# A change to a kernel

A Trainium2 kernel in Tile. Each change is traced through the code before it is run; then its result is given, and at the end why.

## The inputs

From the reference program:

~~~python
D_MODEL = 1024
BATCH = 1
SEQ = 256
DEPTH = 2
HEAD_DIM = 64
A_WIDTH = D_MODEL // 2
A_HEADS = A_WIDTH // HEAD_DIM
DILATED_BRANCHES = ((128, 1), (512, 4), (2048, 16))
BLOCK = 128
B_WIDTH = D_MODEL // 2
B_GROUPS = 4
B_GROUP_CH = B_WIDTH // B_GROUPS
CHUNK = 128
C_WIDTH = D_MODEL // 2
CONV_WIDTH = 31
D_WIDTH = D_MODEL // 2
D_HEADS = D_WIDTH // HEAD_DIM
N_BUCKETS = 32
MAX_DISTANCE = 2048
N_GROUPS = 4
EXPERTS_PER_GROUP = 4
N_EXPERTS = N_GROUPS * EXPERTS_PER_GROUP
EXPERT_TOP_K = 2
D_EXPERT = D_MODEL // 2
EPS = 1e-6
NEG = -1e30
N_EVEN = (DEPTH + 1) // 2
N_ODD = DEPTH // 2
DEPTH_2 = 1
GRID_W = 64
D_A = D_MODEL
A_BLOCKS = 16
A_BW = D_A // A_BLOCKS
CONV_W = 4
RG_C = 8.0
N_HEADS = 16
D_B = N_HEADS * HEAD_DIM
WIN_R = 8
WIN_C = 16
IN_SPLITS = (D_A, D_A, D_B, D_B, D_B, D_B, D_MODEL, D_MODEL)
IN_COLS = sum(IN_SPLITS)
_drawn_inputs = setup_inputs
def setup_inputs(seed=0):
    out = dict(first_inputs(seed))
    for name, value in second_inputs(seed + 1).items():
        if name != "x":
            out[name + "_2"] = value
    return out
def setup_inputs(seed=0):
    import zlib
    import numpy as np
    out = dict(_drawn_inputs(seed))
    spreads = {}
    factors = {'ev_gmlp_ln_g': 3.842,
     'ev_gmlp_ln_b': 8.0,
     'ev_b_s': 2.827,
     'od_b_dw': 7.937,
     'od_conv_ln_g': 2.678,
     'od_conv_ln_b': 8.0,
     'moe_b_group': 8.0,
     'moe_b_router': 8.0,
     'g_pre_2': 3.391,
     'b_r_f_2': 50.764,
     'b_i_f_2': 29.635,
     'b_r_b_2': 59.419,
     'b_i_b_2': 29.833,
     'rpb_2': 8.0,
     'g_final_2': 8.53,
     'conv_b_2': 4.234}
    for name, (base, spread) in spreads.items():
        noise = np.random.default_rng([zlib.crc32(name.encode()), seed]).standard_normal(out[name].shape)
        drawn = base * np.exp(spread * noise) if base else spread * noise
        out[name] = __import__('jax').numpy.asarray(drawn.astype(out[name].dtype))
    for name, factor in factors.items():
        out[name] = (out[name] * factor).astype(out[name].dtype)
    return out
~~~

## The kernel

This version passes the check below. Parts that the changes do not touch are left out, as marked.

~~~python
import math
from contextlib import ExitStack
import numpy as np
import concourse.bass as bass
import concourse.tile as tile
from concourse import mybir
from concourse._compat import with_exitstack
F32 = mybir.dt.float32
F32R = mybir.dt.float32r
BF = mybir.dt.bfloat16
I32 = mybir.dt.int32
AF = mybir.ActivationFunctionType
OP = mybir.AluOpType
AX = mybir.AxisListType
THREE = {mybir.EngineType.PE, mybir.EngineType.DVE, mybir.EngineType.Activation}
PSUM = bass.MemoryType.PSUM
P = 128
D = 1024
NT = 256
KD = D // P
EPS = 1e-6
NEG = -1e30
RING = 12
RING2 = 4
RINGM = 4
RINGX = 1
LAST = 11
# ... lines 28 to 32 left out
TAPS = 5
TAPS2 = 6
TAPSV = 4
LRU = 2
FB = 2
FC = 2
FD = 1
WARM1 = 0
GA = {2: (0, 4), 3: (4, 8), **{e: (2 * (e % 4), 2 * (e % 4) + 2) for e in range(4, 12)}}
PAIR = [("b2_z", t) for t in range(4, 8)]
W = (0, 0, 8, 0, 0, 0, 0)
QKA = (0, 1, 2, 3)
SQD = ((1, 1),)
TRB = "BD"
WARM2 = 0
F1 = 2
PIN = 7
# ... lines 50 to 52 left out
WL = 3
F2 = 0
DVS = (0, 2, 2, 2, 2, 2, 2, 2, 2, 2, 2, 2, 2, 2, 2, 2)
def _t5_bucket(dist):
    d = np.maximum(dist, 1).astype(np.float32)
    large = 16 + (np.log(d / 16) / np.log(2048 / 16) * 16).astype(np.int32)
    return np.where(dist < 16, dist, np.minimum(large, 31)).astype(np.int32)
def _ada(w, first=range(8)):
    n = w.shape[1] // 256
    order = [*first, *range(12, 20), *range(8, 12), *range(20, 24)] if n == 24 else range(n)
    return w.reshape(KD, P, n, 256).transpose(2, 1, 0, 3)[list(order)]
def _ws(w):
    k, n = w.shape[0] // P, w.shape[1] // 256
    return w.reshape(k, P, n, 2, P).transpose(2, 1, 3, 0, 4)
def _ts(w):
    n = w.shape[1] // 512
    return w.reshape(2, 4, P, n, 512).transpose(3, 0, 2, 1, 4).reshape(2 * n, P, 4, 512)
def _col(v):
    return v.reshape(-1, P).T
COLS = {}
# ... lines 73 to 80 left out
NCOLS = _at
def _layout(i):
    A = {}
# ... lines 84 to 144 left out
def model(ctx: ExitStack, tc: tile.TileContext, A, out, stop=None):
    nc = tc.nc
    V, S, T, G = nc.vector, nc.scalar, nc.tensor, nc.gpsimd
    cst = ctx.enter_context(tc.tile_pool(name="cst", bufs=1, reuse_waits="tile"))
    ringp = ctx.enter_context(tc.tile_pool(name="ring", bufs=RING2, reuse_waits="tile"))
    ps = ctx.enter_context(tc.tile_pool(name="ps", bufs=2, space=PSUM, reuse_waits="tile"))
    def bank(tag, name, shape=(P, 512), dt=F32):
        return ps.tile(list(shape), dt, name=name, tag=tag)
    plan, tiles = [], {}
    state = {"half": 0, "loaded": 0, "taken": 0, "freed": 0, "small": 0, "rings": ([], [], [], [])}
    pools = {}
    def flat(ap):
        return ap.rearrange("p a b -> p (a b)") if len(ap.shape) == 3 else (
            ap.rearrange("p a b c -> p (a b c)") if len(ap.shape) == 4 else ap)
    def rings(j):
        if j >= state["small"]:
            return [1]
        open_ = [g for g, n in ((2, "ringm"), (3, "ringx")) if any(a <= j < a + 96 for a in state["moe"]) and n in pools]
        return open_ + ([0] if j >= state["small"] - LAST else [0, 1])
    def load():
        while state["loaded"] < len(plan):
# ... lines 166 to 172 left out
            w = (ringb, ringp, pools.get("ringm"), pools.get("ringx"))[g].tile([P, 2048], F32, name="ring", tag="ring")
# ... lines 174 to 176 left out
    def take(*what):
        assert plan[state["taken"]][0] == what, (plan[state["taken"]][0], what)
        w = tiles.pop(state["taken"])
        state["taken"] += 1
        return w
    def free(n=1):
        state["freed"] += n
        load()
    def moe_plan(l):
        return [((f"moe{l}", e, t), A[f"moe{l}"][e, t]) for e in range(16) for t in range(6)]
    def some(n, a, b):
        return [((n, t), A[n][t]) for t in range(a, b)]
    L0 = [("ev_q", 0, 1, 1), ("ev_q", 1, 1, 1), ("ev_v", 0, 2, 2), ("ev_q", 2, 1, 1), ("ev_q", 3, 1, 1), ("ev_q", 4, 1, 1), ("ev_q", 5, 1, 1), ("ev_v", 2, 2, 2)]
    L1 = [("od_q", t, 1, n) for t, n in ((0, 1), (1, 1), (2, 1), (4, 1), (5, 0), (6, 1), (7, 1))] + [("od_v", 0, 2, 0), ("od_q", 3, 1, 0)]
    def mixed(parts, name, ahead=0):
        out, t = some(name, 8, 8 + ahead), 8 + ahead
        for n, a, step, fills in parts:
            out += some(n, a, a + step) + some(name, t, t + fills)
            t += fills
        return out + some(name, t, 24)
# ... lines 197 to 208 left out
    cols = cst.tile([P, NCOLS], F32, name="cols")
    nc.sync.dma_start(cols, A["cols"])
    def col(n, k=None):
        a, w = COLS[n]
        return cols[:, a:a + w] if k is None else cols[:, a + k:a + k + 1]
    x = [cst.tile([P, D], F32, name=f"x{t}") for t in range(2)]
    for t in range(2):
        nc.sync.dma_start(x[t], A["x"][t * P:(t + 1) * P])
    jp = cst.tile([P, P], F32, name="jp")
    G.iota(jp, pattern=[[1, P]], base=0, channel_multiplier=-1, allow_small_or_imprecise_dtypes=True)
    ident = cst.tile([P, P], F32, name="ident")
    V.tensor_scalar(ident, jp, 0.0, None, op0=OP.is_equal)
    eps = cst.tile([P, 1], F32, name="eps")
    V.memset(eps, EPS)
    ssq = cst.tile([P, 2, 2], F32, name="ssq")
    ssq2 = cst.tile([P, 2, 2], F32, name="ssq2")
    identr = cst.tile([P, P], F32R, name="identr")
    V.tensor_copy(identr, ident)
    identb = cst.tile([P, P], BF, name="identb")
    V.tensor_copy(identb, ident)
    tri = cst.tile([P, P], BF, name="tri")
    V.tensor_scalar(tri, jp, 0.0, None, op0=OP.is_gt)
    onesb = cst.tile([P, P], BF, name="onesb")
    V.memset(onesb, 1.0)
    iota64 = cst.tile([P, 64], F32, name="iota64")
    G.iota(iota64, pattern=[[1, 64]], base=1, channel_multiplier=0, allow_small_or_imprecise_dtypes=True)
    slot = cst.tile([P, 1], F32, name="slot")
    for h in range(2):
        G.iota(slot[64 * h:64 * h + 64], pattern=[[0, 1]], base=1, channel_multiplier=1, allow_small_or_imprecise_dtypes=True)
    w4 = cst.tile([P, 4], F32, name="w4")
    G.iota(w4, pattern=[[-1, 4]], base=4, channel_multiplier=0, allow_small_or_imprecise_dtypes=True)
    par = cst.tile([P, 2, 4], F32, name="par")
# ... lines 241 to 244 left out
    rbias = cst.tile([P, 2, 20], F32, name="rbias")
    sc_ = cst.tile([P, 16], F32, name="silu_c")
# ... lines 247 to 249 left out
    zc = cst.tile([P, KD, 39], F32, name="zc")
    V.memset(zc, 0.0)
    def use_c(ci):
        V.tensor_copy(zc[:, :, 7], sc_[:, 8 * ci:8 * ci + 8])
    use_c(0)
    sel8 = cst.tile([P, 8], F32, name="sel8")
    V.tensor_reduce(sel8, ident.rearrange("p (j n) -> p n j", j=4)[:, 0:8], axis=AX.X, op=OP.add)
    lam = cst.tile([P, 16], F32, name="lam")
    sn = cst.tile([P, 16], F32, name="sn")
    sp_ = cst.tile([P, 16], F32, name="sp_")
    sn2 = cst.tile([P, 16], F32, name="sn2")
    le = cst.tile([P, 16], F32, name="le")
# ... lines 262 to 278 left out
    def bcast(dst, src, by=G):
        n = dst.shape[0]
        by.dma_start(dst, bass.AP(tensor=src.tensor, offset=src.offset, ap=[[0, n], [1, src.shape[-1]]]))
    wk = ctx.enter_context(tc.tile_pool(name="wk", bufs=2, reuse_waits="tile"))
    adap = ctx.enter_context(tc.tile_pool(name="ada", bufs=1, reuse_waits="tile"))
    big = ExitStack()
    ctx.enter_context(big)
    ringb = big.enter_context(tc.tile_pool(name="ringb", bufs=RING - RING2, reuse_waits="tile"))
    load()
    fill = {"gen": iter(()), "tag": "A", "hook": lambda: None}
    def ada_rows(p, w, r, start=True, stop=True):
        for k in range(KD):
            j = k % 4
            T.matmul(p[32 * j:32 * j + 32, :256], zc[:, k, 7 - r:39 - r], w[:, k], start=start and k < 4, stop=stop and k >= 4,
                     skip_group_check=True)
    def ada(name, t0, cols, ends=()):
        tile_of = lambda t: take(name, t0 + t).rearrange("p (k n) -> p k n", k=KD)
        for n, done in cols:
            p = bank(fill["tag"][0], "ada")
            for t in range(n):
                ada_rows(p, tile_of(t), t, t == 0, t == n - 1)
                if t == n - 1:
                    e = adap.tile([P, 256], F32, name="e", tag="e")
# ... lines 302 to 311 left out
        for t, end in enumerate(ends):
# ... lines 313 to 316 left out
            e = adap.tile([P, 256], F32, name="e", tag="e")
# ... lines 318 to 325 left out
        def part(a, b, k):
            def done(p):
                n = a.shape[1]
                at = slice(k, k + n)
                V.tensor_tensor(pairs(b), p[:, 0:n // 2], pairs(col(bsh)[:, at]), op=OP.add)
                V.tensor_tensor(pairs(a), p[:, n // 2:n], pairs(col(bsc)[:, at]), op=OP.add)
                V.scalar_tensor_tensor(a, a, 1.0, col(g)[:, at], op0=OP.add, op1=OP.mult)
            return n_tiles(a), done
# ... lines 334 to 337 left out
    def ada_row(row):
        def to_row(t):
            def end(p, e):
                cs = slice(256 * t, 256 * t + 256)
                T.matmul(p, sel8[:, 0:1].to_broadcast([P, P]), e, start=True, stop=True)
                V.tensor_tensor(row[:, cs], p, row[:, cs], op=OP.add)
            return end
        return [to_row(t) for t in range(4)]
    def ada_dup(row):
        def to_row(t):
            def end(p, e):
                r, cs = slice(64 * (t // 2), 64 * (t // 2) + 64), slice(256 * (t % 2), 256 * (t % 2) + 256)
                T.matmul(p[r], sel8[:, 0:1].to_broadcast([P, 64]), e, start=True, stop=True)
                V.tensor_tensor(row[r, cs], p[r], row[r, cs], op=OP.add)
            return end
        return [to_row(t) for t in range(4)]
    def spread(row, c):
        for h in range(2):
            p = bank("A", "row")
            for k in range(4):
                T.matmul(p[:, k * P:k * P + P], c[:, 4 * h + k:4 * h + k + 1].to_broadcast([P, P]), ident, start=True, stop=True)
            S.activation(row[:, h * 512:h * 512 + 512], p, AF.Copy)
    def fill_with(name, t0, tag, cols, ends=()):
        fill["gen"], fill["tag"] = ada(name, t0, cols, ends), tag
    def some_fill(n=99):
        for _ in range(n):
            if next(fill["gen"], 1):
                break
    mod = {}
    for n in ("a1_0", "b1_0"):
        mod[n] = tuple(cst.tile([P, 4], F32, name=f"{n}_{h}") for h in range(2))
    for n in ("a2_0", "b2_0", "a1_1", "b1_1", "a2_1", "b2_1", "a_2", "b_2"):
        mod[n] = cst.tile([P, 8], F32, name=n)
    g1row = cst.tile([P, D], F32, name="g1row")
    g2dup = cst.tile([P, 512], F32, name="g2dup")
    lk = lambda: pools["lk"]
    def split(w):
        h = pools["hl"].tile([P, 1024], F32R, name="wh", tag="wh")
        if fill.get("dve") and (fill["dve"] > 1 or state["half"] % 2):
            V.tensor_copy(h, w)
        else:
            S.activation(h, w, AF.Copy)
        state["half"] += 1
        l = pools["hl"].tile([P, 1024], F32R, name="wl", tag="wl", bufs=WL)
        V.tensor_tensor(l, w, h.bitcast(F32), op=OP.subtract)
        return h, l
    def proj_ws(what, xh, xl, evac, yh=None, yl=None):
# ... lines 385 to 387 left out
        for c in range(2):
            if c and yh is not None:
                xh, xl = yh, yl
            h, l = parts[c]
# ... lines 392 to 399 left out
    def half_ts(name, t, p, kk, xh, xl, after=None):
        w = take(name, t)
        def products(q, ts):
            h, l = parts[q]
            for c in range(2):
                k = 4 * kk + 2 * q + c
                hk, lk = h[:, c * 512:c * 512 + 512], l[:, c * 512:c * 512 + 512]
                for t in ts:
                    n = slice(t * P, t * P + P)
                    T.matmul(p[t], xh[:, k, n], hk, start=k == 0, stop=False)
                    T.matmul(p[t], xl[:, k, n], hk, start=False, stop=False)
                    T.matmul(p[t], xh[:, k, n], lk, start=False, stop=k == KD - 1)
        parts = []
        for q in range(2):
            parts.append(split(w[:, q * 1024:q * 1024 + 1024]))
            fill["hook"]()
            if after is None:
                products(q, (0, 1))
        if after is not None:
            for t in range(2):
                for q in range(2):
# ... lines 421 to 423 left out
    def proj_ts(name, t0, xh, xl, evac):
        p = [bank("A", "pt0"), bank("A", "pt1")]
        for kk in range(2):
            half_ts(name, t0 + kk, p, kk, xh, xl)
        for t in range(2):
            evac(t, p[t])
    def rsqrt(dst, v, up=0):
        n = v.shape[1]
        i = wk.tile([P, n], I32, name="ri")
        t = wk.tile([P, n], F32, name="rt")
        vs = wk.tile([P, 3, n], F32, name="rv")
        s0 = up - 3
        V.tensor_scalar(i, v.bitcast(I32), 1, None, op0=OP.arith_shift_right)
        V.tensor_scalar(vs[:, 0], v, 4.0 ** -s0, None, op0=OP.mult)
# ... lines 438 to 447 left out
    def square(t, hh, to=None, src=None):
        j = wk.tile([P, 512], F32, name="junk", tag="junk", bufs=1)
        src = x[t][:, hh * 512:hh * 512 + 512] if src is None else src
        return S.activation(j, src, AF.Square, accum_out=(ssq if to is None else to)[:, t, hh:hh + 1])
    def norm_scale():
        ss = wk.tile([P, 2], F32, name="ss")
        rs = wk.tile([P, 2], F32, name="rs")
        V.scalar_tensor_tensor(ss, ssq[:, :, 0], D * EPS, ssq[:, :, 1], op0=OP.add, op1=OP.add)
        rsqrt(rs, ss, 5)
        return rs
    def to_hT(src, rs, a, b, xh, xl, on_act=(), between=None):
        at = lambda v, k: v[k // 4][:, k % 4:k % 4 + 1] if isinstance(v, tuple) else v[:, k:k + 1]
        dg = lk().tile([P, 2, P], F32, name="dg", bufs=1)
        for t in range(2):
            first = V.tensor_scalar(dg[:, t], ident, rs[:, t:t + 1], None, op0=OP.mult)
        if between:
            between()
        fs = {}
        def low(k):
            V.tensor_tensor(xl[:, k], fs[k], xh[:, k].bitcast(F32), op=OP.subtract)
        for k in range(KD):
# ... lines 469 to 474 left out
            fs[k] = lk().tile([P, NT], F32, name="hf")
# ... lines 476 to 484 left out
    def out_proj(name, oh, ol, between=None, midway=lambda: None):
        def ev(hh, t, p):
            tmp = lk().tile([P, 512], F32, name="t1", bufs=1)
            cs = slice(hh * 512, hh * 512 + 512)
            V.tensor_tensor(tmp, p, g1row[:, cs], op=OP.mult)
            V.tensor_tensor(x[t][:, cs], x[t][:, cs], tmp, op=OP.add)
            square(t, hh)
        if between is None:
            for hh in range(2):
                proj_ts(name, 2 * hh, oh, ol, lambda t, p, hh=hh: ev(hh, t, p))
                if hh == 0:
                    midway()
        else:
            p = [[bank(g, "pt0"), bank(g, "pt1")] for g in "AC"]
            between()
            for hh in range(2):
                half_ts(name, 2 * hh, p[hh], 0, oh, ol)
            for hh in range(2):
                half_ts(name, 2 * hh + 1, p[hh], 1, oh, ol)
                for t in range(2):
                    ev(hh, t, p[hh][t])
                if hh == 0:
                    midway()
    def moe_consts(l):
        a2, b2 = mod[f"a2_{l}"], mod[f"b2_{l}"]
        wr = cst.tile([P, KD, 20], F32, name="wr", tag="wr")
        lb = cst.tile([P, 20], F32, name="lb", tag="lb")
        nc.sync.dma_start(wr, A[f"rt{l}"])
        p = bank("A", "rbias")[:, :20]
        for k in range(KD):
            T.matmul(p, b2[:, k:k + 1].to_broadcast([P, P]), wr[:, k], start=k == 0, stop=k == KD - 1)
        V.tensor_tensor(lb, p, rbias[:, l], op=OP.add)
        V.tensor_tensor(wr, wr, a2[:, :, None].to_broadcast([P, KD, 20]), op=OP.mult)
        return wr, lb
# ... lines 519 to 537 left out
    def open_ring(l):
        pools["ringm"] = more_ring.enter_context(tc.tile_pool(name=f"ringm{l}", bufs=RINGM, side="right", reuse_waits="tile"))
        state["rings"][2].clear()
        load()
    def moe(l, wr, lb, pl, late):
        a2, b2 = mod[f"a2_{l}"], mod[f"b2_{l}"]
        with more_ring, tc.tile_pool(name=f"moe{l}", bufs=1, reuse_waits="tile") as mp, \
                tc.tile_pool(name=f"moew{l}", bufs=2, reuse_waits="tile") as mw, ExitStack() as order2, ExitStack() as order:
            order.enter_context(tc.manual_schedule(engines=THREE))
            if RINGX:
                pools["ringx"] = order2.enter_context(tc.tile_pool(name=f"ringx{l}", bufs=RINGX, reuse_waits="tile"))
                state["rings"][3].clear()
                load()
            sm = lambda shape, n, dt=F32: mp.tile([P] + shape, dt, name=n)
            th = mp.tile([P, 2, D], F32R, name="th")
            tl = mp.tile([P, 2, D], F32R, name="tl")
            xT = mw.tile([P, KD, NT], F32, name="xT", tag="xg")[:, 0:4]
            zerob = mw.tile([P, 512], BF, name="zerob", tag="yf", bufs=1)
            V.memset(zerob, 0.0)
            def warm(n):
                if n:
                    p = bank("A", "warm")
                    for _ in range(n):
                        T.matmul(p, zerob[:, :P], zerob, start=True, stop=True, skip_group_check=True)
# ... lines 562 to 574 left out
            def low(t):
                V.scalar_tensor_tensor(tl[:, t], x[t], rs[:, t:t + 1], th[:, t].bitcast(F32), op0=OP.mult, op1=OP.subtract)
# ... lines 577 to 592 left out
            def group():
                got["g"] = yield from top(lg[:, :, 0:4], "g")
            def experts():
                le = lg[:, :, 4:].rearrange("p t (g e) -> p t g e", g=4)
                m1, o1 = yield from top(le, "1", [4])
                e2 = sm([2, 4, 4], "e2")
                V.scalar_tensor_tensor(e2, o1, -3e38, le, op0=OP.mult, op1=OP.add)
                yield
                got["e"] = (m1, o1, *(yield from top(e2, "2", [4])))
            chains = [experts(), group()]
            while chains:
                chains = [c for c in chains if next(c, 1) is None]
            (gm, og), (m1, o1, mm2, o2) = got["g"], got["e"]
            se = sm([2, 4, 4], "se")
# ... lines 607 to 624 left out
            gw = sm([2], "gw")
            gc = sm([8], "gc")
            gates = sm([2, 16], "gates")
            def route_done():
# ... lines 629 to 647 left out
            def places(g):
                oh = mw.tile([P, 2, 4, 64], F32R, name="oh", bufs=1)
                for t in range(2):
                    V.tensor_tensor(oh[:, t], iota64[:, None, :].to_broadcast([P, 4, 64]),
                                    r[:, t, 4 * g:4 * g + 4, None].to_broadcast([P, 4, 64]), op=OP.is_equal)
                return oh
            def gather(oh, dst, ks, high_first=False):
                banks = [bank("A", "gat") for _ in range(len(ks) // 2)]
                parts = [(0, th), (0, tl), (1, th), (1, tl)]
                for ns in (((0, 1, 2), (3,)) if high_first else ((0, 1, 2, 3),)):
# ... lines 658 to 669 left out
            def slot_gates(g, oh):
                pg = bank("B", "pg")[:, :8].rearrange("p (i e) -> p i e", i=2)
                for i in range(2):
                    for t in range(2):
                        T.matmul(pg[:, i], oh[:, t, 2 * i:2 * i + 2].bitcast(F32), gates[:, t, 4 * g:4 * g + 4], start=t == 0, stop=t == 1)
                gs = mw.tile([P, 2, 4], F32, name="gs")
                V.tensor_tensor(gs, pg, par, op=OP.mult)
                V.tensor_reduce(gc[:, 2 * g:2 * g + 2], gs, axis=AX.X, op=OP.add)
            def oht_of(e, off):
                p = bank("B", "oht")[:, :256]
                for t in range(2):
                    T.matmul(p[:, t * P:t * P + P], rb[:, t, e:e + 1].to_broadcast([P, P]), identb, start=True, stop=True)
                o = mw.tile([P, NT], F32R, name="oht")
                V.tensor_scalar(o, p, off, None, op0=OP.is_equal)
                return o
            def up(e, w, xg, hh, midway=lambda: None):
                u0 = 64 * (e % 2)
                us, gs_ = slice(u0, u0 + 64), slice(64 - u0, 128 - u0)
                p = bank("A", "gu")[:, :256]
                wg = w[2 * hh].rearrange("p (k n) -> p k n", k=KD)
                wu = w[2 * hh + 1].rearrange("p (k n) -> p k n", k=KD)
                for k in range(KD):
                    T.matmul(p[gs_], xg[:, k], wg[:, k], start=k == 0, stop=k == KD - 1)
                    T.matmul(p[us], xg[:, k], wu[:, k], start=k == 0, stop=k == KD - 1)
                    if k == 3:
                        midway()
                return p
            def hidden(e, p, gate, tag=""):
                u0 = 64 * (e % 2)
                us, gs_ = slice(u0, u0 + 64), slice(64 - u0, 128 - u0)
                hs = mw.tile([P, 256], F32, name="hs", bufs=1)
                hd = mw.tile([P, 256], F32, name="hd", tag="hd" + tag, bufs=1 if tag else 2)
                S.activation(hs[us], p[gs_], AF.Silu)
                V.scalar_tensor_tensor(hd[us], hs[us], gate, p[us], op0=OP.mult, op1=OP.mult)
                return hd
            def turn(e, hd, ht, hh):
                us = slice(64 * (e % 2), 64 * (e % 2) + 64)
                pt = bank("B", "hidT")[:, :128].rearrange("p (c s) -> p c s", c=2)
                for c in range(2):
                    T.transpose(pt[:, c], hd[us, c * P:c * P + P], ident[us, us])
                V.tensor_copy(ht[:, 2 * hh:2 * hh + 2], pt)
            def down(y, w, ht, kk, cs=slice(0, 512)):
                for k in (2 * kk, 2 * kk + 1):
                    wd = w[4 + k // 2].rearrange("p (c h n) -> p c h n", c=2, h=2)
                    for h in range(2):
                        T.matmul(y[64 * h:64 * h + 64, cs], ht[:, k], wd[:, k % 2, h, cs], start=k == 0 and cs.start == 0, stop=k == 3,
                                 skip_group_check=cs != slice(0, 512))
            def gated(y, into=None, cs=slice(0, 512)):
                yf, Y = into or (mw.tile([P, 512], F32, name="yf", tag="yf", bufs=1), Yx)
                V.tensor_tensor(yf[:, cs], y[:, cs], g2dup[:, cs], op=OP.mult)
                for h in range(2):
                    a, b = slice(64 * h, 64 * h + 64), slice(64 - 64 * h, 128 - 64 * h)
                    S.activation(Y[a, h, cs], yf[a, cs], AF.Copy)
                    V.tensor_tensor(Y[b, h, cs], yf[a, cs], Y[a, h, cs].bitcast(F32), op=OP.subtract)
                return yf, Y
            def scatter(o, Y, cs=slice(0, 512)):
                for h in range(2):
                    for t in range(2):
                        T.matmul(z[t][h][:, cs], o[:, t * P:t * P + P], Y[:, h, cs], start=False, stop=True, skip_group_check=True)
            halves = (slice(0, 256), slice(256, 512))
            def finish(y, w, ht, o):
                into = None
                for cs in halves:
                    down(y, w, ht, 1, cs)
                    into = gated(y, into, cs)
                for cs in halves:
                    scatter(o, into[1], cs)
            def more_tokens(e, w, b, nv):
                if b < 3:
                    tc.mark_branch_hint_location(f"more{l}_{e}_{b + 1}", hint=nv > b, engines=[mybir.EngineType.PE])
                us = slice(64 * (e % 2), 64 * (e % 2) + 64)
                oe = mp.tile([P, 2, 2, 64], F32R, name="oe")
                re = mp.tile([P, 2], F32, name="re")
                V.tensor_scalar(re, r[:, :, e], -64.0 * b, None, op0=OP.add)
                for t in range(2):
                    V.tensor_tensor(oe[:, t], iota64[:, None, :].to_broadcast([P, 2, 64]),
                                    re[:, t:t + 1, None].to_broadcast([P, 2, 64]), op=OP.is_equal)
                off = mp.tile([P, 1], F32, name="off")
                V.tensor_scalar(off, slot, 64.0 * b, None, op0=OP.add)
                xe = mw.tile([P, KD, 64], F32, name="xe", tag="yf", bufs=1)
                for k4 in range(2):
                    pe = bank("A", "gat")
                    for k in range(4 * k4, 4 * k4 + 4):
                        ks, c0 = slice(k * P, k * P + P), P * (k % 4)
                        n = 0
                        for t in range(2):
                            for src in (th, tl):
                                T.matmul(pe[:, c0:c0 + P], src[:, t, ks], oe[:, t], start=n == 0, stop=n == 3)
                                n += 1
                    for k in range(4 * k4, 4 * k4 + 4):
                        c0 = P * (k % 4)
                        if k % 2:
                            S.activation(xe[:, k], pe[:, c0:c0 + 64], AF.Identity, scale=a2[:, k:k + 1], bias=b2[:, k:k + 1])
                        else:
                            V.tensor_scalar(xe[:, k], pe[:, c0:c0 + 64], a2[:, k:k + 1], b2[:, k:k + 1], op0=OP.mult, op1=OP.add)
                o = oht_of(e, off)
                pq = bank("B", "pq")[:, :1]
                for t in range(2):
                    T.matmul(pq, oe[:, t].bitcast(F32), gates[:, t, e:e + 1], start=t == 0, stop=t == 1)
                ge1 = mp.tile([P, 1], F32, name="ge1")
                V.tensor_copy(ge1, pq)
                ht = mw.tile([P, 4, 64], F32, name="ht")
                p0 = up(e, w, xe, 0)
                hd0 = hidden(e, p0, ge1[us], "x")
                p1 = up(e, w, xe, 1, lambda: turn(e, hd0, ht, 0))
                hd1 = hidden(e, p1, ge1[us], "x")
                y = bank("B", "y")
                for cs in halves:
                    down(y, w, ht, 0, cs)
                turn(e, hd1, ht, 1)
                finish(y, w, ht, o)
            def more(e, w, nv):
                def block(b):
                    with tc.If(nv > b - 1, label=f"more{l}_{e}" + (f"_{b}" if b > 1 else "")):
                        with tc.manual_schedule(engines=THREE):
                            more_tokens(e, w, b, nv)
                        if b < 3:
                            block(b + 1)
                block(1)
            def half(e, w, xg, hh, between=None):
                u0 = 64 * (e % 2)
                p = up(e, w, xg[:, :, 64 * (e % 4):64 * (e % 4) + 64], hh)
                free(2)
                if between:
                    between()
                return hidden(e, p, gc[u0:u0 + 64, e // 2:e // 2 + 1])
            xg = mw.tile([P, KD, 256], F32, name="xg", tag="xg")
            oh = places(0)
            xb = sm([16], "xb")
            V.tensor_scalar(xb, pr[:, 2], 64.0, None, op0=OP.is_gt)
            for c in (128.0, 192.0):
# ... lines 801 to 804 left out
            for k in (0, 4):
                gather(oh, xg, range(k, k + 4), True)
                some_fill(99 if k else FD)
                warm(W[5 + k // 4])
            route_done()
            nv = nc.values_load(xi[0:1, 0:1], min_val=0, max_val=3)
            tc.mark_branch_hint_location(f"more{l}_0", hint=nv > 0, engines=[mybir.EngineType.PE])
            w = [take(f"moe{l}", 0, t) for t in range(6)]
            hd0 = half(0, w, xg, 0, lambda: slot_gates(0, oh))
            z = [[bank("C", "z"), bank("C", "z")], [bank("D", "z"), bank("D", "z")]]
            for t in range(2):
                for h in range(2):
                    T.matmul(z[t][h], zerob[:, :P], zerob, start=True, stop=True, skip_group_check=True)
                    src = x[t][:, h * 512:h * 512 + 512]
                    if h:
                        S.activation(z[t][h], src, AF.Copy)
                    else:
                        V.tensor_copy(z[t][h], src)
            order.close()
            Yx = cst.tile([P, 2, 512], F32R, name="Y", tag="x0")
            for e in range(16):
                more(e, w, nv)
                with ExitStack() as part:
                    if e == 15:
                        if l == 1:
                            fg = x[1]
                            junk2 = mp.tile([P, 512], F32, name="junk2", tag="tl")
                        tail.enter_context(tc.manual_schedule(engines=THREE))
                    else:
                        part.enter_context(tc.manual_schedule(engines={mybir.EngineType.PE}))
                    ht = mw.tile([P, 4, 64], F32, name="ht")
                    turn(e, hd0, ht, 0)
                    if e < 15:
                        nv = nc.values_load(xi[0:1, e + 1:e + 2], min_val=0, max_val=3)
                        tc.mark_branch_hint_location(f"more{l}_{e + 1}", hint=nv > 0, engines=[mybir.EngineType.PE])
                    o = oht_of(e, slot)
                    if e == 15:
                        if l == 1:
                            spread(fg, col("fin"))
                    hd1 = half(e, w, xg, 1)
                    y = bank("B", "y")
                    for cs in halves if e == 15 else (slice(0, 512),):
                        down(y, w, ht, 0, cs)
                    turn(e, hd1, ht, 1)
                    if e in GA:
                        ks = GA[e]
                        if ks[0] == 0:
                            oh = places(e // 4 + 1)
                            xn = mw.tile([P, KD, 256], F32, name="xg", tag="xg")
                        for k in range(*ks, 2):
                            gather(oh, xn, range(k, k + 2))
                    if e == 15:
                        finish(y, w, ht, o)
                        free(2)
                        x[0] = cst.tile([P, D], F32, name="x0")
# ... lines 860 to 875 left out
                        break
                    down(y, w, ht, 1)
                    free(2)
                    Y = gated(y)[1]
                    w = [take(f"moe{l}", e + 1, t) for t in range(6)]
                    if e % 4 == 3:
                        xg = xn
                        slot_gates(e // 4 + 1, oh)
                    hd0 = half(e + 1, w, xg, 0)
                    scatter(o, Y)
        pools.pop("ringm")
        pools.pop("ringx", None)
        return sq
    tail = ExitStack()
    def behind(done):
        st = ExitStack()
        for i in done:
            st.enter_context(tc.issue_after(i.ins))
        return st
    early = ExitStack()
    a0 = early.enter_context(tc.tile_pool(name="a0", bufs=1, side="right", reuse_waits="tile"))
    with tc.tile_pool(name="act0", bufs=1, reuse_waits="tile") as pools["act"], \
            tc.tile_pool(name="lk0", bufs=2, reuse_waits="tile") as pools["lk"], tc.tile_pool(name="hl0", bufs=HL0, reuse_waits="tile") as pools["hl"]:
        bcast(g1row, A["drows"][0], nc.sync)
        relb = a0.tile([P, 8, 256], F32, name="relb")
        nc.sync.dma_start(relb, A["relb"])
        wst = a0.tile([P, 4, P], F32, name="wst")
        nc.sync.dma_start(wst, A["wst"])
        rows = a0.tile([P, 1536], F32, name="rows")
# ... lines 905 to 915 left out
        xh = pools["act"].tile([P, KD, NT], F32R, name="xh", tag="xh")
        xl = pools["act"].tile([P, KD, NT], F32R, name="xl", tag="xl")
        to_hT(x, rs, mod["a1_0"], mod["b1_0"], xh, xl, HT0)
        dl = lk().tile([P, 256], F32, name="dl", tag="sb")
        G.iota(dl, pattern=[[-1, 256]], base=128, channel_multiplier=1, allow_small_or_imprecise_dtypes=True)
        cnt = lk().tile([P, 256], F32, name="cntb", tag="pb")
        V.tensor_scalar(cnt, dl, 128.0, None, op0=OP.is_le)
        for st in (4, 16):
            mi = lk().tile([P, 256], I32, name="mi", tag="t1", bufs=1)
            V.tensor_copy(mi, dl)
            V.tensor_scalar(mi, mi, st - 1, None, op0=OP.bitwise_and)
            mf = lk().tile([P, 256], F32, name="mf", tag="hf")
            V.tensor_copy(mf, mi)
            V.scalar_tensor_tensor(cnt, mf, 0.0, cnt, op0=OP.is_equal, op1=OP.add)
        ge = lk().tile([P, 256], F32, name="ge", tag="hf")
# ... lines 931 to 933 left out
        lc = lk().tile([P, 256], F32, name="lc", tag="sg")
# ... lines 935 to 941 left out
        qT = a0.tile([P, 4, NT], F32, name="qT")
        kT = a0.tile([P, 4, NT], F32, name="kT")
        uT = a0.tile([P, 4, NT], F32, name="uT")
        vg = a0.tile([P, 2, 2, 512], F32, name="vg")
# ... lines 946 to 952 left out
            def ev(c, p, i=i):
                j = 2 * i + c
                if j < 4:
                    V.tensor_scalar(qT[:, j], p, 0.125, None, op0=OP.mult)
                else:
                    V.tensor_copy(kT[:, j - 4], p)
# ... lines 959 to 963 left out
        oh = pools["act"].tile([P, KD, NT], F32R, name="xh", tag="xh")
        ol = pools["act"].tile([P, KD, NT], F32R, name="xl", tag="xl")
        st6 = a0.tile([P, 2, 6], F32, name="st6")
        mv = a0.tile([P, 2, 2], F32, name="mv")
        lrs = a0.tile([P, 2], F32, name="lrs")
# ... lines 969 to 973 left out
        for t in range(2):
# ... lines 975 to 980 left out
            t1 = lk().tile([P, 4, P], F32, name="t1", bufs=1)
# ... lines 982 to 985 left out
        for hp in range(4):
# ... lines 987 to 993 left out
            for p, (h, r) in zip(sc, two):
                sb = lk().tile([P, 384], F32, name="sb")
                mx = wk.tile([P, 4], F32, name="mx")
# ... lines 997 to 999 left out
                dn = wk.tile([P, 2], F32, name="dn")
# ... lines 1001 to 1008 left out
                pb = lk().tile([P, 384], F32, name="pb")
# ... lines 1010 to 1023 left out
        with tc.tile_pool(name="lx0", bufs=1, reuse_waits="tile") as lx:
            xT = lx.tile([P, 4, NT], F32, name="xT")
            out_proj("ev_o", oh, ol, midway=lambda: logits(pl, xT, rt[0], 0))
    if stop == "xa0":
        for t in range(2):
# ... lines 1029 to 1036 left out
    e1 = early.enter_context(tc.tile_pool(name="e1", bufs=1, side="right", reuse_waits="tile"))
    with tc.tile_pool(name="a1", bufs=1, reuse_waits="tile") as a1, tc.tile_pool(name="act1", bufs=1, reuse_waits="tile") as pools["act"], \
            tc.tile_pool(name="lk1", bufs=2, reuse_waits="tile") as pools["lk"], tc.tile_pool(name="hl1", bufs=HL1, reuse_waits="tile") as pools["hl"]:
# ... lines 1040 to 1044 left out
        xh = pools["act"].tile([P, KD, NT], F32R, name="xh", tag="xh")
        xl = pools["act"].tile([P, KD, NT], F32R, name="xl", tag="xl")
        done = (sq, *to_hT(x, rs, mod["a1_1"], mod["b1_1"], xh, xl, HT1, lambda: some_fill(AH1)))
        tail.close()
        negtri = e1.tile([P, P], F32, name="negtri")
        V.tensor_scalar(negtri, jp, 0.0, -1.0, op0=OP.is_le, op1=OP.mult)
        negone = e1.tile([P, P], F32, name="negone")
        V.memset(negone, -1.0)
        meanw = a1.tile([P, P], F32, name="meanw")
        V.memset(meanw, 1.0 / 512)
        msk = e1.tile([P, 2, P], F32R, name="msk")
        for c in range(2):
            V.tensor_scalar(msk[:, c], jp, 0.0, NEG, op0=OP.is_le, op1=OP.mult)
        wdw = a1.tile([P, 124], F32, name="wdw")
        V.tensor_scalar(wdw, col("wdw"), 0.5, None, op0=OP.mult)
        glu = e1.tile([P, 4, 30 + NT], F32, name="glu")
        V.memset(glu[:, :, 0:30], 0.0)
        cv = a1.tile([P, 4, NT], F32, name="cv")
        qT = e1.tile([P, 4, NT], F32, name="qT")
        kT = e1.tile([P, 4, NT], F32, name="kT")
        taps = [(c, j) for c in range(4) for j in range(31)]
        ready = set()
        def some_taps(n):
            while n and taps and taps[0][0] in ready:
                c, j = taps.pop(0)
                n -= 1
                w = wdw[:, c * 31 + j:c * 31 + j + 1]
                if j == 0:
                    V.tensor_scalar(cv[:, c], glu[:, c, 0:NT], w, col("bdw", c), op0=OP.mult, op1=OP.add)
                else:
                    V.scalar_tensor_tensor(cv[:, c], glu[:, c, j:j + NT], w, cv[:, c], op0=OP.mult, op1=OP.add)
        def od_proj(i, fills, n=TAPS):
            hold = {}
            def ev(c, p):
                some_taps(n)
                if i < 4:
                    if c == 0:
                        hold["s"] = lk().tile([P, NT], F32, name="sg")
# ... lines 1083 to 1094 left out
        v = e1.tile([P, 2, 512], F32, name="v")
# ... lines 1096 to 1104 left out
        oh = pools["act"].tile([P, KD, NT], F32R, name="oh", tag="xh")
        ol = pools["act"].tile([P, KD, NT], F32R, name="ol", tag="xl")
        fill["tag"] = "A"
        zs, abs_, ats, pos, late = {}, {}, {}, {}, {}
        def scores(h):
            hp, r = h // 2, slice(64 * (h % 2), 64 * (h % 2) + 64)
            zz = zs[h] = bank("CD"[h % 2], "zz")
            T.matmul(zz[:, 0:128], kT[r, hp, 128:256], qT[r, hp, 128:256], start=True, stop=False, skip_group_check=True)
            T.matmul(zz[:, 128:384], kT[r, hp, 0:128], qT[r, hp, 0:256], start=False, stop=False, skip_group_check=True)
            T.matmul(zz[:, 0:256], identr, msk, start=False, stop=True, skip_group_check=True)
            ab = abs_[h] = e1.tile([P, 384], F32, name="ab", tag="ab", bufs=3)
            S.activation(ab, zz[:, :384], AF.Abs)
            S.activation(ab, ab, AF.Exp, scale=-1.0)
            S.activation(ab, ab, AF.Ln, bias=1.0)
        def soft(h):
            late[h, 0] = V.scalar_tensor_tensor(abs_[h], zs[h][:, :384], 0.0, abs_[h], op0=OP.max, op1=OP.add)
        def weights(h):
            zz, ab = zs[h], abs_[h]
            T.matmul(zz[:, 0:128], negtri, ab[:, 0:128], start=False, stop=False, skip_group_check=True)
            T.matmul(zz[:, 128:384], negtri, ab[:, 128:384], start=False, stop=False, skip_group_check=True)
            T.matmul(zz[:, 256:384], negone, ab[:, 0:128], start=False, stop=True, skip_group_check=True)
            at = ats[h] = e1.tile([P, 384], F32, name="pb", tag="pb", bufs=2)
            late[h, 1] = S.activation(at, zz[:, :384], AF.Exp)
        def values(h):
            hp, r, at = h // 2, slice(64 * (h % 2), 64 * (h % 2) + 64), ats[h]
            if h % 2 == 0:
                pos[hp] = bank("B", "po")[:, :256]
            po = pos[hp]
            T.matmul(po[r], v[:, 0, h * 64:h * 64 + 64], at[:, 128:384], start=True, stop=False)
            T.matmul(po[r, 128:256], v[:, 1, h * 64:h * 64 + 64], at[:, 0:128], start=False, stop=True)
            if h % 2:
                S.activation(oh[:, hp], po, AF.Copy)
                V.tensor_tensor(ol[:, hp], po, oh[:, hp].bitcast(F32), op=OP.subtract)
# ... lines 1138 to 1158 left out
        def norm_conv():
# ... lines 1160 to 1165 left out
            for c in range(4):
                sq = lk().tile([P, NT], F32, name="hf")
                S.activation(sq, cv[:, c], AF.Square)
                T.matmul(pv, meanw, sq, start=c == 0, stop=c == 3)
            rs = lk().tile([P, NT], F32, name="sg")
# ... lines 1171 to 1180 left out
        xT = a1.tile([P, 4, NT], F32, name="xT", tag="cv")
# ... lines 1182 to 1194 left out
    with tc.tile_pool(name="b2", bufs=1, reuse_waits="tile") as b2, tc.tile_pool(name="act2", bufs=2, reuse_waits="tile") as pools["act"], tc.tile_pool(name="lk2", bufs=2, reuse_waits="tile") as pools["lk"], \
            tc.tile_pool(name="hl2", bufs=HL2, reuse_waits="tile") as pools["hl"], tc.tile_pool(name="b2w", bufs=2, reuse_waits="tile") as bw:
        grow = g1row
        bcast(grow, A["drows"][2])
        ss = wk.tile([P, 2], F32, name="ss")
        s2 = wk.tile([P, 2], F32, name="s2")
        r2 = wk.tile([P, 2], F32, name="r2")
# ... lines 1202 to 1206 left out
        xh = pools["act"].tile([P, KD, NT], F32R, name="xh", tag="xh")
        xl = pools["act"].tile([P, KD, NT], F32R, name="xl", tag="xl")
        done = (sq, *to_hT(x, r2, mod["a_2"], mod["b_2"], xh, xl, HT2, lambda: some_fill(B2F)))
        tail.close()
        rs = wk.tile([P, 2], F32, name="rs")
# ... lines 1212 to 1215 left out
        xc = b2.tile([P, KD, NT], F32, name="xc", tag="xc")
        ys = b2.tile([P, KD, NT], F32, name="ys")
        xs = b2.tile([P, KD, NT], F32, name="xs", tag="zb")
        qT = b2.tile([P, KD, NT], F32, name="qT")
        kT = b2.tile([P, KD, NT], F32, name="kT")
        def lru():
            for q in range(2):
                R = b2.tile([P, 4, 2, NT], F32, name="lr", tag="lr")
                I = b2.tile([P, 4, 2, NT], F32, name="li", tag="li")
                a = b2.tile([P, 4, 2, NT], F32, name="la", tag="la")
                for j in range(4):
                    c = 4 * q + j
                    lw = bw.tile([P, 4, 64], F32, name="lw")
# ... lines 1229 to 1241 left out
                for j in range(4):
                    w = bw.tile([P, 2, NT], F32, name="w")
# ... lines 1244 to 1261 left out
        def some_lru(n=99):
            for _ in range(n):
                if next(steps, 1):
                    break
# ... lines 1266 to 1287 left out
        def tanh1(p):
            f = lk().tile([P, NT], F32, name="sg")
            S.activation(f, p, AF.Tanh, scale=0.5)
            return f
        zb = b2.tile([P, KD, NT], F32, name="zb", tag="zb")
# ... lines 1293 to 1299 left out
        yh = pools["act"].tile([P, KD, NT], F32R, name="xh", tag="xh")
        yl = pools["act"].tile([P, KD, NT], F32R, name="xl", tag="xl")
        for i in range(4):
            def ev(c, p, i=i):
                j = 2 * i + c
                f = lk().tile([P, NT], F32, name="hf")
                V.scalar_tensor_tensor(f, tanh1(p), 1.0, p, op0=OP.add, op1=OP.mult)
                V.scalar_tensor_tensor(f, f, 0.5, ys[:, j], op0=OP.mult, op1=OP.mult)
                S.activation(yh[:, j], f, AF.Copy)
                V.tensor_tensor(yl[:, j], f, yh[:, j].bitcast(F32), op=OP.subtract)
            proj_ws(("b2_z", 4 + i), xh, xl, ev)
        v = b2.tile([P, 2, D], F32, name="v", tag="la")
        for hh in range(2):
            proj_ts("b2_v", 2 * hh, xh, xl, lambda t, p, hh=hh: V.tensor_copy(v[:, t, hh * 512:hh * 512 + 512], p))
        mg = b2.tile([P, KD, NT], F32, name="mg", tag="xc")
        ah = b2.tile([P, KD, NT], F32R, name="ah", tag="lr")
        al = b2.tile([P, KD, NT], F32R, name="al", tag="li")
        probs = {}
        def attend(hp):
            nb = bw.tile([P, 2, 384], F32, name="nb")
# ... lines 1320 to 1325 left out
            for s, sc in enumerate(scs):
                sb = lk().tile([P, 2, 256], F32, name="sb", tag="sb", bufs=4)
                mx = wk.tile([P, 4], F32, name="mx")
                dn = wk.tile([P, 2], F32, name="dn")
# ... lines 1330 to 1338 left out
        def values(hp):
            po = bank("D", "po")[:, :256]
            pbs = []
            for s in range(2):
# ... lines 1343 to 1347 left out
                pb = lk().tile([P, 2, 256], F32, name="pb", tag="pb")
# ... lines 1349 to 1354 left out
            f = lk().tile([P, NT], F32, name="hf")
# ... lines 1356 to 1361 left out
            def ev(c, p, i=i, hold=hold):
                if c == 0:
                    hold["s"] = tanh1(p)
                else:
                    V.scalar_tensor_tensor(mg[:, i], hold["s"], 1.0, p, op0=OP.add, op1=OP.mult)
# ... lines 1367 to 1370 left out
        for i in range(8):
            hold = {}
            def ev(c, p, i=i, hold=hold):
                if c == 0:
                    hold["s"] = tanh1(p)
                else:
                    f = lk().tile([P, NT], F32, name="hf")
                    V.scalar_tensor_tensor(f, hold["s"], 1.0, p, op0=OP.add, op1=OP.mult)
                    V.tensor_tensor(mg[:, i], mg[:, i], f, op=OP.add)
            proj_ws(("b2_z", 16 + i), xh, xl, ev, ah, al)
        oh = pools["act"].tile([P, KD, NT], F32R, name="xh", tag="xh")
        ol = pools["act"].tile([P, KD, NT], F32R, name="xl", tag="xl")
# ... lines 1383 to 1385 left out
        fg = b2.tile([P, D], F32, name="fg2", tag="qT")
        bcast(fg, A["drows"][4])
        y = b2.tile([P, 2, D], F32, name="y", tag="kT")
        rs = wk.tile([P, 2], F32, name="rs")
        ss = wk.tile([P, 2], F32, name="ss")
        def residual(hh, t, p):
            tmp = lk().tile([P, 512], F32, name="t1", bufs=1)
            cs = slice(hh * 512, hh * 512 + 512)
            V.tensor_tensor(tmp, p, grow[:, cs], op=OP.mult)
            V.tensor_tensor(x[t][:, cs], x[t][:, cs], tmp, op=OP.add)
            square(t, hh)
            V.tensor_tensor(y[:, t, cs], x[t][:, cs], fg[:, cs], op=OP.mult)
        proj_ts("b2_o", 0, oh, ol, lambda t, p: residual(0, t, p))
        p = [bank("A", "pt0"), bank("A", "pt1")]
        half_ts("b2_o", 2, p, 0, oh, ol)
        def finish(t):
            residual(1, t, p[t])
            V.scalar_tensor_tensor(ss[:, t:t + 1], ssq[:, t, 0:1], D * EPS, ssq[:, t, 1:2], op0=OP.add, op1=OP.add)
            rsqrt(rs[:, t:t + 1], ss[:, t:t + 1], 5)
            S.activation(y[:, t, 0:512], y[:, t, 0:512], AF.Copy, scale=rs[:, t:t + 1])
            S.dma_start(out[t * P:(t + 1) * P, 0:512], y[:, t, 0:512])
            V.tensor_scalar(y[:, t, 512:], y[:, t, 512:], rs[:, t:t + 1], None, op0=OP.mult)
            nc.sync.dma_start(out[t * P:(t + 1) * P, 512:], y[:, t, 512:])
        half_ts("b2_o", 3, p, 1, oh, ol, finish)
def _build(ins):
    import concourse.bacc as bacc
    nc = bacc.Bacc("TRN2", target_bir_lowering=False, num_devices=1)
    A = {n: nc.dram_tensor(n, a.shape, mybir.dt.from_np(a.dtype), kind="ExternalInput").ap() for n, a in ins.items()}
    out = nc.dram_tensor("out", (NT, D), F32, kind="ExternalOutput").ap()
    with tile.TileContext(nc) as tc:
        model(tc, A, out)
    return nc
def kernel(**inputs):
    from concourse.bass_utils import run_bass_kernel_spmd
    ins = _layout(inputs)
    nc = _build(ins)
    r = run_bass_kernel_spmd(nc, [ins], core_ids=[0])
    return r.results[0]["out"].reshape(1, NT, D)
~~~

## The check

Each version is built for the chip and then run in the instruction-level simulator with its race detector on. The run must end, and the outputs must be finite and agree with the reference within bounds. A version can fail by a data race, a semaphore race, a deadlock, NaN or inf, wrong values, a read of memory that it has not written, or a refusal by the build. The simulator fills memory that was never written with NaN and refuses most reads of bytes that still belong to an earlier tile. Tile gives a tile its slot at its first write; tiles of one tag take their slots in the order in which the code first writes them, while other ready work may be reordered; a deadlock over slots is found when the kernel is built.

## Change 1, to the kernel above

~~~diff
--- before.py
+++ after.py
@@ -682,10 +682,10 @@
                 o = mw.tile([P, NT], F32R, name="oht")
                 V.tensor_scalar(o, p, off, None, op0=OP.is_equal)
                 return o
-            def up(e, w, xg, hh, midway=lambda: None):
+            def up(e, w, xg, hh, midway=lambda: None, p=None):
                 u0 = 64 * (e % 2)
                 us, gs_ = slice(u0, u0 + 64), slice(64 - u0, 128 - u0)
-                p = bank("A", "gu")[:, :256]
+                p = bank("A", "gu")[:, :256] if p is None else p
                 wg = w[2 * hh].rearrange("p (k n) -> p k n", k=KD)
                 wu = w[2 * hh + 1].rearrange("p (k n) -> p k n", k=KD)
                 for k in range(KD):
@@ -734,7 +734,7 @@
                     into = gated(y, into, cs)
                 for cs in halves:
                     scatter(o, into[1], cs)
-            def more_tokens(e, w, b, nv):
+            def more_tokens(e, w, b, nv, pe):
                 if b < 3:
                     tc.mark_branch_hint_location(f"more{l}_{e}_{b + 1}", hint=nv > b, engines=[mybir.EngineType.PE])
                 us = slice(64 * (e % 2), 64 * (e % 2) + 64)
@@ -748,7 +748,6 @@
                 V.tensor_scalar(off, slot, 64.0 * b, None, op0=OP.add)
                 xe = mw.tile([P, KD, 64], F32, name="xe", tag="yf", bufs=1)
                 for k4 in range(2):
-                    pe = bank("A", "gat")
                     for k in range(4 * k4, 4 * k4 + 4):
                         ks, c0 = slice(k * P, k * P + P), P * (k % 4)
                         n = 0
@@ -769,9 +768,9 @@
                 ge1 = mp.tile([P, 1], F32, name="ge1")
                 V.tensor_copy(ge1, pq)
                 ht = mw.tile([P, 4, 64], F32, name="ht")
-                p0 = up(e, w, xe, 0)
+                p0 = up(e, w, xe, 0, p=pe[:, :256])
                 hd0 = hidden(e, p0, ge1[us], "x")
-                p1 = up(e, w, xe, 1, lambda: turn(e, hd0, ht, 0))
+                p1 = up(e, w, xe, 1, lambda: turn(e, hd0, ht, 0), pe[:, 256:])
                 hd1 = hidden(e, p1, ge1[us], "x")
                 y = bank("B", "y")
                 for cs in halves:
@@ -779,20 +778,19 @@
                 turn(e, hd1, ht, 1)
                 finish(y, w, ht, o)
             def more(e, w, nv):
-                def block(b):
+                def block(b, pe=None):
                     with tc.If(nv > b - 1, label=f"more{l}_{e}" + (f"_{b}" if b > 1 else "")):
+                        pe = pe or bank("A", "gat")
                         with tc.manual_schedule(engines=THREE):
-                            more_tokens(e, w, b, nv)
+                            more_tokens(e, w, b, nv, pe)
                         if b < 3:
-                            block(b + 1)
+                            block(b + 1, pe)
                 block(1)
-            def half(e, w, xg, hh, between=None):
+            def half(e, w, xg, hh):
                 u0 = 64 * (e % 2)
                 p = up(e, w, xg[:, :, 64 * (e % 4):64 * (e % 4) + 64], hh)
                 free(2)
-                if between:
-                    between()
-                return hidden(e, p, gc[u0:u0 + 64, e // 2:e // 2 + 1])
+                return hidden(e, p, gc[u0:u0 + 64, e // 2:e // 2 + 1]) if hh else p
             xg = mw.tile([P, KD, 256], F32, name="xg", tag="xg")
             oh = places(0)
             xb = sm([16], "xb")
@@ -810,7 +808,6 @@
             nv = nc.values_load(xi[0:1, 0:1], min_val=0, max_val=3)
             tc.mark_branch_hint_location(f"more{l}_0", hint=nv > 0, engines=[mybir.EngineType.PE])
             w = [take(f"moe{l}", 0, t) for t in range(6)]
-            hd0 = half(0, w, xg, 0, lambda: slot_gates(0, oh))
             z = [[bank("C", "z"), bank("C", "z")], [bank("D", "z"), bank("D", "z")]]
             for t in range(2):
                 for h in range(2):
@@ -820,10 +817,13 @@
                         S.activation(z[t][h], src, AF.Copy)
                     else:
                         V.tensor_copy(z[t][h], src)
+            p0 = half(0, w, xg, 0)
+            slot_gates(0, oh)
             order.close()
             Yx = cst.tile([P, 2, 512], F32R, name="Y", tag="x0")
             for e in range(16):
                 more(e, w, nv)
+                hd0 = hidden(e, p0, gc[64 * (e % 2):64 * (e % 2) + 64, e // 2:e // 2 + 1])
                 with ExitStack() as part:
                     if e == 15:
                         if l == 1:
@@ -881,7 +881,7 @@
                     if e % 4 == 3:
                         xg = xn
                         slot_gates(e // 4 + 1, oh)
-                    hd0 = half(e + 1, w, xg, 0)
+                    p0 = half(e + 1, w, xg, 0)
                     scatter(o, Y)
         pools.pop("ringm")
         pools.pop("ringx", None)
~~~

### Trace

1. The hunks in order.
 - `up` gains `p=None` and draws bank "A" only when none is given.
 - `more_tokens` gains `pe` and loses its `bank("A", "gat")` per `k4`.
 - The two `up` calls there get `pe[:, :256]` and `pe[:, 256:]`.
 - `block` draws one tag-A bank inside the outermost If and passes it to the nested Ifs.
 - `half` loses `between` and returns the raw bank for `hh == 0`.
 - `half(0, ...)` and `slot_gates(0, oh)` move after the set-up of `z`.
 - `hidden(e, p0, ...)` moves to after `more(e, w, nv)`.
 - The end of the loop keeps `p0` rather than `hd0`.

2. PSUM budget. Pool `ps` has `bufs=2` with tags A, B, C, D at one 2 KiB bank each, 8 banks in all. No tag is new. `z` holds both C and both D slots. The question is how many A slots are needed at once, because `p0` now lives across the If.

3. Tag A at e = 0. The last `gather` banks feed `xg`, which `up` reads, so they are evacuated ahead of `p0`'s matmuls. `p0` takes one slot. In `more(0)`, `pe` takes the other. The old body would have drawn four A tiles there; the new body draws one, since both `up` calls receive slices. Nested blocks 2 and 3 get the same `pe`, as `pe or bank(...)` keeps the given tile. The peak is 2 of 2. After the If, `hidden(0, p0, ...)` reads `p0` and lets it go, then `half(0, w, xg, 1)` draws the `hh=1` bank.

4. Middle trip, e = 5. `GA[5]` is (2, 4): one `gather` call with `len(ks) // 2` = 1 bank, after the `half(5, ..., 1)` bank. `half(6, ..., 0)` then draws `p0`. The readers of the earlier A banks (`hidden` for hd1, the gather evacuation into `xn`) are all written before `more(6)`, and none depends on anything after it. The If finds one A slot free or becoming free.

5. Last trip, e = 15. `more(15)` uses `pe`, while `p0` keeps its slot. Then `hidden(15, p0, ...)` is written before `tail.enter_context` and before `spread`, which draws two A banks. Could `spread`'s second bank wait on `p0` while `hidden` waits on `spread`? `hidden` needs `p0`, `gc[:, 7]`, an `hd` slot, whose former readers are earlier `turn` calls, and the single `hs` slot, whose former readers are earlier `hidden` calls. None comes from `spread`, so no cycle forms.

6. Reuse of `pe` within one block. For `k4=0`, PE fills columns 0 to 511; ScalarE and VectorE read `pe[:, c0:c0 + 64]` into `xe[:, 0..3]`. For `k4=1`, PE writes the same columns. It is the same tile object, so these are recorded write-after-read dependencies. The three engines are in manual order, and the order is the code's: matmuls, reads, matmuls, reads. No reader of round 0 needs round 1. The cost is overlap only.

7. Accumulation flags. The Trainium skill's PSUM page says a first matmul clears written bits of the whole bank on the quadrants it writes. Inside `k4`, each group of four matmuls on `c0` has `start=n == 0, stop=n == 3` and closes before the next column block opens. In `up(e, w, xe, 0)`, `p[gs_]` and `p[us]` interleave over k, but each is 64 partitions, so they occupy different quadrants and neither start clears the other. `up(..., 1)` starts at k = 0 on `pe[:, 256:]`: that clears bits of columns 0 to 255 too, but that group closed at k = 7 and its data remain. No open sum is lost.

8. Bank collision between halves. `hidden(e, p0, ge1[us], "x")` reads `pe[:, :256]` with `S.activation` and `V.scalar_tensor_tensor`; the following `up` writes `pe[:, 256:]`. The columns are disjoint but the bank and quadrants are shared, which the same PSUM page calls a collision if simultaneous. Both are slices of one tile, and Tile serializes any same-bank pair of two engines within a tensor, so the first matmul of `hh=1` waits for both reads. Does `hidden` need that `up`? It needs only `p0`, `ge1`, `hs` and `hd`. The midway `turn(e, hd0, ht, 0)` at k = 3 reads a finished `hd0` and writes tag B. No loop.

9. Shapes. `pe` is [128, 512] F32. `up` writes `p[gs_]` as [64, 256], 1024 bytes per partition, starting at byte 0 or 1024 of the bank. Each matmul stays inside one bank. Start partitions 0 and 64 are unchanged.

10. `half`. For `hh=1` it still returns `hidden(...)` and for `hh=0` it returns `p`. Callers: `p0 = half(0, w, xg, 0)`, `hd1 = half(e, w, xg, 1)`, `p0 = half(e + 1, w, xg, 0)`. All match, and no call passes `between` any more. `free(2)` still runs once per half, so the count for the ring is unchanged. It already ran before `more`, which reads `w[0]`, so the pending reload and that later read are related as before: the tile is released only after its accessors.

11. Gate bytes. `slot_gates(0, oh)` writes `gc[:, 0:2]` before the loop; `hidden(0, ...)` reads `gc[0:64, 0:1]`, afterwards. For e = 3, `slot_gates(1, oh)` writes `gc[:, 2:4]`; at the next trip `hidden(4, ...)` reads index 2, rows 0 to 63. At e = 15 the index is 7, rows 64 to 127, written by `slot_gates(3, oh)` at e = 11. Inside the If, nothing writes `gc`; block gates use `ge1`. The slice start `64 * (e % 2)` equals the old `u0`.

12. `hs` and `hd`. `hs` has `bufs=1`. In the If, `hs` is written and read twice, then the main `hidden` writes a new one. Reads are of `hs[us]`, the half just written. Main `hd` has two slots, hd0 and hd1, each read by a `turn`; `hdx` is separate. `hd0` no longer spans the If, which lowers pressure.

13. Moving `z` before `p0`. `zerob` (tag "yf") is last read by the `z` matmuls, and the next tile of that tag, `xe` or `yf`, comes afterwards. `x[t]` is read by the copies into `z` before `Yx` takes tag "x0". In PE order, the z matmuls precede `up(0)`; the copies on VectorE and ScalarE need nothing from `up(0)`. The `pg` tile in tag B is read by `V.tensor_tensor(gs, pg, par)` before the If, leaving tag B for `oht`, `pq`, `turn` and `y` as before.

14. The scope of `pe`. It is drawn inside the outer If, first written in that block, and last used in a nested If that may be skipped. If skipped, the outer block's accesses are the final ones; if taken, the nested block writes before it reads through `start=n == 0`. No instruction outside the If touches `pe`. How the builder places the slot release over nested Ifs is not printed, and `p0`, written before and read after an If, resembles `z`, which crosses every If.

15. Weighing. Bodies of `gather`, `load`, `route_done` and `top` are partly left out; the printed lines decide the slot counts. No wrong value, unwritten read or cycle was found. The riskiest new access is `up` on `pe[:, 256:]` beside `hidden`'s read of `pe[:, :256]`, closed by both being slices of the tile made at `pe = pe or bank("A", "gat")`. The forecast is a pass, with the nested lifetime of `pe` as the remaining doubt.

Verdict before the run: it passes the check (chance of passing: 87 in 100).

### Result

The version passed the check.

## Why change 1 passed

A near version deadlocked:

~~~text
DeadlockException: Deadlock detected!
Tile oh_4751 (needed by I-4752, InstTensorTensor from kernel.py::651) is waiting for a slot of tag 'oh' (without tag= or offset=, a tile's tag is its name) of pool 'moew0' (bufs=1); all of that tag's slots are held by oh_3581.
Tile gat_1964 (needed by I-1950, BassTileConditionalBlock from kernel.py::783) is waiting for a slot of tag 'A' of pool 'ps' (bufs=2); only 1 of that tag's slots is held (by gu_1919), but this control-flow block can't start until as many are free as its body uses.
[cut]
~~~

From that version to this one:

~~~diff
--- before.py
+++ after.py
@@ -735,5 +735,5 @@
                 for cs in halves:
                     scatter(o, into[1], cs)
-            def more_tokens(e, w, b, nv):
+            def more_tokens(e, w, b, nv, pe):
                 if b < 3:
                     tc.mark_branch_hint_location(f"more{l}_{e}_{b + 1}", hint=nv > b, engines=[mybir.EngineType.PE])
@@ -748,5 +748,4 @@
                 V.tensor_scalar(off, slot, 64.0 * b, None, op0=OP.add)
                 xe = mw.tile([P, KD, 64], F32, name="xe", tag="yf", bufs=1)
-                pe = bank("A", "gat")
                 for k4 in range(2):
                     for k in range(4 * k4, 4 * k4 + 4):
@@ -780,10 +779,11 @@
                 finish(y, w, ht, o)
             def more(e, w, nv):
-                def block(b):
+                def block(b, pe=None):
                     with tc.If(nv > b - 1, label=f"more{l}_{e}" + (f"_{b}" if b > 1 else "")):
+                        pe = pe or bank("A", "gat")
                         with tc.manual_schedule(engines=THREE):
-                            more_tokens(e, w, b, nv)
+                            more_tokens(e, w, b, nv, pe)
                         if b < 3:
-                            block(b + 1)
+                            block(b + 1, pe)
                 block(1)
             def half(e, w, xg, hh):
~~~

The risk is tag A of pool `ps`, which has `bufs=2`. `p0` is now drawn before `more(e, w, nv)` and read after it, so one A slot stays held across every If. The body of the If may therefore use only one more.

The near version drew `pe = bank("A", "gat")` inside `more_tokens`, once per nested block. Its message says the conditional block cannot start "until as many are free as its body uses", while only one slot is held, by `gu_1919`. One is free, so the body needed more than one. The likely reading is that the nested blocks' own `gat` tiles were counted together. The `oh` line is likely a consequence: `oh_3581` still holds the only slot, and later work waits behind the block that cannot start.

This version draws one tile, `pe = pe or bank("A", "gat")`, under the outermost If, and hands it down with `block(b + 1, pe)`. `up` takes `pe[:, :256]` and `pe[:, 256:]` in place of fresh banks. The body then needs one A slot beside `p0`, which makes two of two. The slot rule comes from the message; the number of tiles comes from the code.

Reusing the bank is ordered because all its accesses go to one tile, where Tile tracks dependencies by bank, and each accumulation group closes before the next opens on the same quadrants.

On a chip. No chip run of this version is shown, and a pass in the simulator leaves that open.

The trace in hindsight. The forecast was right. Step 3 decided it: one slot for `p0`, one for `pe`, passed to blocks 2 and 3. Steps 7 and 8 close the flags and the bank sharing. Step 3 has one wrong count: "The old body would have drawn four A tiles there". That holds for one block (two `gat`, two `gu`), but the old nest of three blocks draws twelve. Step 12 makes the same slip: "In the If, `hs` is written and read twice" holds for one block, and the nest of three does so up to six times; its conclusion stands. Step 14 left open how the builder places the slot release over nested Ifs; the pass settles that the shared tile fits, and the near version's message shows that the If needs as many free slots of tag A as its body uses. The trace did not state that rule. Steps 4 and 10 touch `gather` and `load`, whose bodies are partly left out.

To carry over. When a tile is made to live across a Tile If, count the slots of its tag that the whole body uses, nested Ifs included, and check that they fit beside the held one; a tile drawn once in the outermost If and passed down fitted here where one drawn per block did not.
